# A change to a kernel

A Trainium2 kernel in raw Bass. Each change is traced through the code before it is run; then its result is given, and at the end why.

## The inputs

From the reference program:

~~~python
D_MODEL = 1024
BATCH = 1
SEQ = 256
DEPTH = 2
N_MIXERS = 3
CHUNK = 64
D_FF = 2816
LN_EPS = 1e-5
NORM_EPS = 1e-6
DN_ALPHA = (2 * DEPTH) ** 0.25
DN_BETA = (8 * DEPTH) ** -0.25
GLA_HEADS = 4
GLA_DK = D_MODEL // (2 * GLA_HEADS)
GLA_DV = D_MODEL // GLA_HEADS
GLA_KEY = GLA_HEADS * GLA_DK
GLA_VAL = GLA_HEADS * GLA_DV
GLA_RANK = 16
GLA_TAU = 16.0
GLA_SPLITS = (GLA_KEY, GLA_KEY, GLA_VAL, GLA_VAL, GLA_RANK)
RET_HEADS = 4
RET_DK = D_MODEL // RET_HEADS
RET_DV = 2 * D_MODEL // RET_HEADS
RET_KEY = RET_HEADS * RET_DK
RET_VAL = RET_HEADS * RET_DV
RET_SPLITS = (RET_KEY, RET_KEY, RET_VAL, RET_VAL)
ROPE_BASE = 10000.0
SSD_INNER = 2 * D_MODEL
SSD_HEADDIM = 64
SSD_HEADS = SSD_INNER // SSD_HEADDIM
SSD_GROUPS = 4
SSD_HPG = SSD_HEADS // SSD_GROUPS
SSD_STATE = 128
SSD_CONV = 4
SSD_CONV_DIM = SSD_INNER + 2 * SSD_GROUPS * SSD_STATE
SSD_SPLITS = (SSD_INNER, SSD_CONV_DIM, SSD_HEADS)
N_LAYERS_A = len(range(0, DEPTH, N_MIXERS))
DEPTH_2 = 1
HEAD_DIM = 64
def setup_inputs(seed=0):
    out = dict(first_inputs(seed))
    for name, value in second_inputs(seed + 1).items():
        if name != "x":
            out[name + "_2"] = value
    return out
def setup_inputs(seed=0):
    import zlib
    import numpy as np
    out = dict(_drawn_inputs(seed))
    spreads = {}
    factors = {'gla_b_gate': 5.616,
     'gla_norm_g': 8.0,
     'ret_norm_g': 24.624,
     'b_forget_2': 64.0,
     'ln1_b_2': 2.925,
     'ln2_b_2': 2.869}
    for name, (base, spread) in spreads.items():
        noise = np.random.default_rng([zlib.crc32(name.encode()), seed]).standard_normal(out[name].shape)
        drawn = base * np.exp(spread * noise) if base else spread * noise
        out[name] = __import__('jax').numpy.asarray(drawn.astype(out[name].dtype))
    for name, factor in factors.items():
        out[name] = (out[name] * factor).astype(out[name].dtype)
    return out
~~~

## The kernel

This version passes the check below. Parts that the changes do not touch are left out, as marked.

~~~python
from contextlib import ExitStack
import concourse.bass as bass
import numpy as np
from concourse import mybir
F32 = mybir.dt.float32
F32R = mybir.dt.float32r
U32 = mybir.dt.uint32
ALU = mybir.AluOpType
ACT = mybir.ActivationFunctionType
AX_X = mybir.AxisListType.X
P = 128
D = 1024
TOK = 256
TB = TOK // P
KC = D // P
NCOL = 512
TILE = 2048
POOL_COLS = 1024
RING = 3
# ... lines 20 to 22 left out
GLA_HEADS, GLA_DK, GLA_DV, GLA_RANK, GLA_TAU = 4, 128, 256, 16, 16.0
CHUNK = 64
RET_HEADS, RET_DK, RET_DV = 4, 256, 512
HEADS, HEAD_DIM = 8, 64
IDX_HEADS = 16
# ... lines 28 to 53 left out
def build(nc, io):
    ctx = ExitStack()
    with ctx:
        def sb(name, shape, dt=F32, where=ctx):
            return where.enter_context(nc.sbuf_tensor(name, shape, dt))
        def sem(name):
            return ctx.enter_context(nc.semaphore(name))
# ... lines 61 to 82 left out
        xn = sb("normalised", [P, TB, D])
        resid = sb("residual", [P, TB, D])
        ln_rows = sb("ln_rows", [P, 2, D])
        cst = sb("constants", [P, 4, P])
        ident, tri, later_of, ones = (cst[:, i, :] for i in range(4))
        squares = sb("squares", [P, D])
        bank = ctx.enter_context(nc.psum_tensor("psum", [P, 8, NCOL], F32))
        acc = bank[:, 0:4, :]
# ... lines 91 to 93 left out
        as_pair = lambda t: t.rearrange("p (a b) t -> p a (b t)", a=2)
        two = lambda t: t.rearrange("p (c t) -> p c t", c=2)
        with ExitStack() as ph:
            silu_g = sb("silu_gate", [P, 2, TOK], F32, ph)
            gate_up = sb("gate_up", [P, 4, TOK], F32, ph)
            hid = sb("hidden", [P, 4, TOK], F32, ph)
# ... lines 100 to 124 stand in the diff
        with ExitStack() as ph:
            r_qk = sb("ret_qkT", [P, 2, KC, TOK], F32, ph)
            r_v = sb("ret_v", [P, TB, 2 * D], F32R, ph)
            r_g = sb("ret_g", [P, TB, 2 * D], F32, ph)
# ... lines 129 to 134 left out
            with ExitStack() as over:
                r_cst = sb("ret_constants", [P, 2 * TOK + RET_HEADS * CAUSAL], F32, over)
# ... lines 137 to 141 left out
            r_sum = r_g[:, 0, 0:D].rearrange("p (j b t) -> p j b t", j=2, b=2)
# ... lines 143 to 145 left out
        with ExitStack() as ph:
# ... lines 147 to 149 left out
            with ExitStack() as over:
                a_p = sb("att_p", [P, HEADS, CAUSAL], F32, over)
# ... lines 152 to 175 left out
            sig = [as_pair(a_q[:, 1]), as_pair(a_k[:, 1]), squares[:, :].rearrange("p (t c) -> p t c", t=TB), a_v[:, 0]]
# ... lines 177 to 184 left out
        pair_free = [sem("pair_free0"), sem("pair_free1")]
# ... lines 186 to 195 left out
        var_ready, rstd_ready = sem("var_ready"), sem("rstd_ready")
        xn_ready, resid_ready = sem("xn_ready"), sem("resid_ready")
        rows_loaded = sem("rows_loaded")
        turned, turned_hi, operand_ready = sem("turned"), sem("turned_hi"), sem("operand_ready")
# ... lines 200 to 205 stand in the diff
        gla_loaded, ret_loaded, att_loaded = sem("gla_loaded"), sem("ret_loaded"), sem("att_loaded")
# ... lines 207 to 213 stand in the diff
        rot_ready, rope_done = sem("rot_ready"), sem("rope_done")
        rs_ready, rs_decayed = sem("rs_ready"), sem("rs_decayed")
        rs_hi, rs_split, v_split = sem("rs_hi"), sem("rs_split"), sem("v_split")
        ret_o, ret_normed = sem("ret_o"), sem("ret_normed")
# ... lines 218 to 232 left out
        pairs = [work[:, 0:2, :], work[:, 2:4, :]]
        quarter_pair = [pairs[0], pairs[0], pairs[1], pairs[0]]
        ret_hi = lambda c: r_hi2[:, c:c + 2, :] if c < KC else x_hi[:, c - KC:c - KC + 2, :]
        block_acc = lambda tb: acc[:, 2 * tb:2 * tb + 2, :]
# ... lines 237 to 243 left out
        order = ["ln1", "gla", "ln2", "ln3", "ln4", "ret", "ln5", "ln6", "mrg", "ln7"]
# ... lines 245 to 249 left out
        groups = ((1, range(0, 4)), (1, range(4, 8)), (0, range(8)))
        block_cols = lambda tb: slice(P, CAUSAL) if tb else slice(0, P)
        merge = [("gate", 0, 0), ("gate", 0, 1), ("gate", 0, 2), ("up", 0, 0), ("up", 0, 1),
# ... lines 253 to 259 stand in the diff
        ret_count = lambda u: 6 + u // 2
        pair_count = lambda u: 12 if u == 0 else (13 if u < 8 else 14) + u // 2
        block = ctx.enter_context(nc.Block())
        @block.sync
        def _(sp):
            in_parts = lambda n, parts: io["weights"][n].rearrange("p n -> (p n)").rearrange("(k p n) -> k p n", k=parts, p=P)
            first_tile, second_tile = in_parts(0, 4), in_parts(1, 2)
            def load_chunks(g):
                sp.dma_start(x_turned[:, g * NCOL:(g + 1) * NCOL], io["x_turned"][g]).then_inc(chunks_loaded[g], 16)
            def load_quarter(k):
                sp.dma_start(raw[:, 0, k * NCOL:(k + 1) * NCOL], first_tile[k]).then_inc(quarter_loaded[k] if k < 3 else weight_loaded[0], 16)
# ... lines 271 to 277 left out
            sp.dma_start(raw[:, 1, 0:D], second_tile[0]).then_inc(half_loaded, 16)
            load_chunks(3)
            sp.dma_start(raw[:, 1, D:], second_tile[1]).then_inc(weight_loaded[1], 16)
            sp.dma_start(raw[:, 2, :], io["weights"][2]).then_inc(weight_loaded[2], 16)
            sp.dma_start(ident, io["constants"][:, 0, :]).then_inc(ident_loaded, 16)
            rounds = (N_TILES - RING) // RING
            with sp.Fori(0, rounds) as i:
                for n in range(RING, 2 * RING):
                    src = io["weights"][bass.ds(sp.snap(i * RING + n), 1)].rearrange("a p n -> (a p) n")
                    sp.wait_ge(lo_split, i * RING + (n - RING + 1))
                    sp.dma_start(raw[:, n % RING, :], src).then_inc(weight_loaded[n % RING], 16)
# ... lines 289 to 298 left out
        def _(pool):
            step = [0]
            def link(ins):
                step[0] += 1
                ins.then_inc(pool_step, 1)
# ... lines 304 to 312 left out
            def split_lo_piece(n, ln):
                s = slot_of(n)
                pool.wait_ge(piece_hi, ln)
                nc.gpsimd.tensor_tensor(w_lo[:, s, 0:POOL_COLS], raw[:, s, 0:POOL_COLS], w_hi[:, s, 0:POOL_COLS].bitcast(F32),
                                        ALU.subtract).then_inc(piece_split, 1)
            def load_rows(ln):
                for j in range(2):
                    pool.dma_start(ln_rows[:, j, :], io["ln_rows"][2 * (ln - 1) + j:2 * (ln - 1) + j + 1, :]
                                   .to_broadcast([P, D])).then_inc(rows_loaded, 16)
            def residual(tb, alpha):
                nc.gpsimd.tensor_scalar(resid[:, tb, :], xn[:, tb, :], alpha, 0.0, ALU.mult, ALU.add).then_inc(resid_ready, 1)
# ... lines 324 to 382 left out
        def _(act):
# ... lines 384 to 388 left out
            def split_hi(n, i=0, first_piece=False):
                if n >= N_TILES:
                    return
                s = slot_of(n)
                act.wait_ge(weight_loaded[s], i * 16 + 16 * (n // RING + 1))
                if n >= RING:
                    act.wait_ge(weights_used, i * RING + (n - RING + 1))
                if first_piece:
                    nc.scalar.activation(w_hi[:, s, 0:POOL_COLS], raw[:, s, 0:POOL_COLS], ACT.Copy).then_inc(piece_hi, 1)
                whole = slice(POOL_COLS if first_piece else 0, 2 * D)
                nc.scalar.activation(w_hi[:, s, whole], raw[:, s, whole], ACT.Copy).then_inc(hi_split, 1)
# ... lines 400 to 409 left out
            def layer_norm(ln, end):
                for tb in range(TB):
                    act.wait_ge(mean_ready, 2 * (ln - 1) + tb + 1)
                    for b in range(2):
                        cols = slice(b * NCOL, (b + 1) * NCOL)
                        act.wait_ge(evacuated, 4 * (ln - 1) + 2 * tb + b + 1)
                        nc.scalar.activation(squares[:, cols], acc[:, 2 * tb + b, :], ACT.Square, bias=scaled_mean[:, tb, b:b + 1],
                                             scale=D ** -0.5, accum_out=moment[:, tb, b:b + 1]).then_inc(half_moment[b], 1)
                    act.wait_ge(half_moment[1], 2 * (ln - 1) + tb + 1)
                    act.wait_ge(surplus_ready, 2 * (ln - 1) + tb + 1)
                    nc.scalar.activation(ln_rstd[:, tb:tb + 1], moment[:, tb, 3:4], ACT.Identity, bias=moment[:, tb, 1:2],
                                         scale=-1.0).then_inc(var_ready, 1)
# ... lines 422 to 432 left out
            def ffn(n0, f):
# ... lines 434 to 453 left out
                def summed_step(j, i=0):
# ... lines 455 to 459 left out
                    for at, banks in halves_of(j):
                        nc.scalar.activation(gate_up[:, at:at + 2, :], against_lo(banks), ACT.Copy).then_inc(against_lo_copied, 1)
# ... lines 462 to 472 left out
            def against_lo_half(what, half, n, banks, out, scale=1.0):
                if half:
                    act.wait_ge(weights_used, n + 2)
                else:
                    act.wait_ge(half_ready, half_value(what))
                nc.scalar.activation(out, against_lo(banks), ACT.Copy, scale=scale).then_inc(wide_copied, 1)
            def unit(n, u, out, func=ACT.Copy, scale=1.0):
                split_hi(n + 3)
                act.wait_ge(weights_used, n + 2)
                src = pairs[u % 2]
                ins = nc.scalar.activation(out, src, func, scale=scale)
                ins.then_inc(pair_free[u % 2], 1)
                split_hi(n + 4)
            def quarter_hi_first(n, k):
                cols = slice(k * NCOL, (k + 1) * NCOL)
                act.wait_ge((half_loaded if k < 2 else weight_loaded[1]) if n else quarter_loaded[k] if k < 3 else weight_loaded[0], 16)
                nc.scalar.activation(w_hi[:, n, cols], raw[:, n, cols], ACT.Copy).then_inc(first_hi if k < 3 else hi_split, 1)
            def x_hi_first(g):
                act.wait_ge(chunks_loaded[g], 16)
                nc.scalar.activation(x_hi[:, 2 * g:2 * g + 2, :], x_raw[:, 2 * g:2 * g + 2, :], ACT.Copy).then_inc(x_hi_done, 1)
# ... lines 493 to 504 left out
            act.dma_start(g_gain[:, :], io["gla_gain"]).then_inc(gla_loaded, 16)
# ... lines 506 to 508 left out
            nc.scalar.activation(g_tail_parts[:, :, :], g_tail[:, :, :], ACT.Copy).then_inc(tail_hi_done, 1)
            unit(n, 0, g_v[:, :, 0:512])
            act.wait_ge(low_ready, 1)
            nc.scalar.activation(g_low[:, :], acc[:, 0, 0:TOK], ACT.Copy).then_inc(low_copied, 1)
            flat = lambda t: t.rearrange("p h t -> p (h t)")
            unit(n + 2, 1, g_v[:, :, 512:1024])
# ... lines 515 to 530 stand in the diff
                    last = nc.scalar.activation(x_hi[:, 4 * b + half:4 * b + 4:2, tb * P:(tb + 1) * P],
                                                pairs[b][:, tb, :].rearrange("p (c t) -> p c t", c=4)[:, half::2, :],
                                                ACT.Copy, scale=g_gain[:, half:half + 1])
                last.then_inc(turned_hi, 1)
            def gate_copied(u):
                act.wait_ge(pair_free[u % 2], u // 2 + 1)
                act.sem_inc(unit_copied, 1)
            def square_sums(tb):
                for h in range(GLA_HEADS):
                    act.wait_ge(gla_o, 2 * tb + h // 2 + 1)
                    src = acc[:, 2 * tb + h // 2, (h % 2) * GLA_DV:(h % 2 + 1) * GLA_DV]
                    link(nc.scalar.activation(g_junk[:, :], src, ACT.Square,
# ... lines 543 to 545 left out
            nc.scalar.activation(g_r[:, :, 0:512], pairs[0], ACT.Silu).then_inc(pair_free[0], 1)
# ... lines 547 to 554 left out
            nc.scalar.activation(g_r[:, :, 512:1024], pairs[1], ACT.Silu).then_inc(pair_free[1], 1)
# ... lines 556 to 579 left out
            for u in range(5, 8):
                unit(n, u, r_v[:, :, (u - 4) * 512:(u - 3) * 512])
                n += 2
                if u == 6:
                    act.wait_ge(rs_decayed, RET_HEADS)
                    nc.scalar.activation(s_hi, r_s, ACT.Copy).then_inc(rs_hi, 1)
            def quarter_hi(h):
                for b in range(2):
                    act.wait_ge(turned, turns["ret"] + 2 * h + b + 1)
                    nc.scalar.activation(ret_hi(4 * h + 2 * b), two(quarter_pair[h][:, b, :]), ACT.Copy).then_inc(turned_hi, 1)
            for u in range(8, 12):
# ... lines 591 to 594 left out
                nc.scalar.activation(r_g[:, :, (u - 8) * 512:(u - 7) * 512], pairs[u % 2], ACT.Silu).then_inc(pair_free[u % 2], 1)
                act.wait_ge(pair_free[u % 2], ret_count(u))
# ... lines 597 to 636 left out
            def softmax_exp(br, g):
                tb, heads = groups[g]
                act.wait_ge(max_ready, 3 * br + g + 1)
                for h in heads:
                    ins = nc.scalar.activation(a_p[:, h, block_cols(tb)], a_p[:, h, block_cols(tb)], ACT.Exp,
# ... lines 642 to 650 left out
            def stick_abs(r):
                rows = slice(4 * r, 4 * r + 4)
                act.wait_ge(sb_masked, r + 1)
                link(nc.scalar.activation(a_pt[:, rows, :], a_p[:, rows, :], ACT.Abs))
            def stick_small(r):
                rows = slice(4 * r, 4 * r + 4)
                link(nc.scalar.activation(a_pt[:, rows, :], a_pt[:, rows, :], ACT.Exp, scale=-1.0))
            def stick_ln(r):
                rows = slice(4 * r, 4 * r + 4)
# ... lines 660 to 665 left out
            def stick_exp(r):
                rows = slice(4 * r, 4 * r + 4)
                act.wait_ge(sb_t, r + 1)
                nc.scalar.activation(a_p[:, rows, :], a_p[:, rows, :], ACT.Exp).then_inc(sb_exp, 1)
            def gate(j):
# ... lines 671 to 675 left out
                ins = nc.scalar.activation(sig_of(half, b), pairs[u % 2], ACT.Sigmoid)
# ... lines 677 to 687 left out
            rows = HEAD_DIM + IDX_HEADS + HEADS
# ... lines 689 to 797 left out
        def _(dve):
# ... lines 799 to 805 left out
            def split_lo(n, i=0):
                if n >= N_TILES:
                    return
                s = slot_of(n)
                dve.wait_ge(hi_split, i * RING + (n + 1))
                nc.vector.tensor_tensor(w_lo[:, s, :], raw[:, s, :], w_hi[:, s, :].bitcast(F32),
                                        ALU.subtract).then_inc(lo_split, 1)
            def turn_lo(what, hi, lo, banks, swap=0):
                for b in banks:
                    dve.wait_ge(turned_hi, turns[what] + b + 1)
                    pair = lambda t: t[:, 2 * b:2 * b + 2, :]
# ... lines 817 to 896 left out
            def sum_half(what, half, banks, out, scale=1.0):
                dve.wait_ge(wide_copied, copied_value(what, half))
                return nc.vector.scalar_tensor_tensor(out=out, in0=against_hi(banks), scalar=scale, in1=out, op0=ALU.mult, op1=ALU.add)
            def ffn(n0, f):
                j0 = f * FFN_STEPS
                def hidden(j, up, i=0):
                    dve.wait_ge(silu_done, i * 3 + j + 1)
                    nc.vector.tensor_tensor(hid[:, 0:2, :], silu_g[:, :, :], up, ALU.mult).then_inc(hid_done, 1)
                def hidden_lo(j, slot, src, i=0):
                    dve.wait_ge(hid_hi_done, i * 3 + j + 1)
                    nc.vector.tensor_tensor(hid_lo[:, 2 * slot:2 * slot + 2, :], src,
                                            hid_hi[:, 2 * slot:2 * slot + 2, :].bitcast(F32),
                                            ALU.subtract).then_inc(hid_ready, 1)
# ... lines 910 to 913 left out
                def last_step(j, n):
                    split_lo(n + 2)
                    sum_half(f"ffn{f}", 0, pairs[0], gate_up[:, 0:2, :]).then_inc(last_gate_summed, 1)
# ... lines 917 to 942 left out
            def quarter_lo_first(n, k):
                cols = slice(k * NCOL, (k + 1) * NCOL)
                dve.wait_ge(first_hi if k < 3 else hi_split, 3 * n + k + 1 if k < 3 else n + 1)
                nc.vector.tensor_tensor(w_lo[:, n, cols], raw[:, n, cols], w_hi[:, n, cols].bitcast(F32),
                                        ALU.subtract).then_inc(first_lo if k < 3 else lo_split, 1)
            def x_lo_first(g):
                dve.wait_ge(x_hi_done, g + 1)
                part = lambda t: t[:, 2 * g:2 * g + 2, :]
                nc.vector.tensor_tensor(part(x_lo), part(x_raw), part(x_hi).bitcast(F32), ALU.subtract).then_inc(x_lo_done, 1)
# ... lines 952 to 963 left out
            def tail_lo(lo, whole, hi, count):
                dve.wait_ge(tail_hi_done, count)
                nc.vector.tensor_tensor(lo[:, :, :], whole[:, :, :], hi[:, :, :].bitcast(F32), ALU.subtract).then_inc(tail_ready, 1)
            dve.wait_ge(gla_loaded, 16 * 5)
            dve.wait_ge(tail_hi_done, 1)
# ... lines 969 to 975 stand in the diff
            dve.wait_ge(z_ready, 1)
            for h in range(GLA_HEADS):
                last = nc.vector.tensor_scalar(g_z[:, h, :], acc[:, h, 0:TOK], g_bg[:, h:h + 1], None, ALU.add)
# ... lines 979 to 984 stand in the diff
                                                op0=ALU.min, op1=ALU.subtract))
            for h in range(GLA_HEADS):
                last = nc.vector.tensor_tensor_scan(g_cum[:, h, :], block_keep, g_z[:, h, :], 0.0, ALU.mult, ALU.add)
            link(last)
            cum_b = g_cum[:, :, :].rearrange("p h (b t) -> p (h b) t", t=P)
            nc.vector.tensor_tensor(k_far, g_cum[:, :, P - 1:P].to_broadcast([P, GLA_HEADS, P]), g_cum[:, :, 0:P], ALU.subtract)
# ... lines 991 to 1011 stand in the diff
                head = lambda h: (slice(h * GLA_DV, (h + 1) * GLA_DV), acc[:, 2 * tb + h // 2, (h % 2) * GLA_DV:(h % 2 + 1) * GLA_DV],
# ... lines 1013 to 1024 stand in the diff
                dve.wait_ge(dve_step, step[0])
# ... lines 1026 to 1032 stand in the diff
                    part = lambda t: t[:, 4 * b + half:4 * b + 4:2, tb * P:(tb + 1) * P]
                    last = nc.vector.scalar_tensor_tensor(
                        out=part(x_lo), in0=pairs[b][:, tb, :].rearrange("p (c t) -> p c t", c=4)[:, half::2, :],
                        scalar=g_gain[:, half:half + 1], in1=part(x_hi).bitcast(F32), op0=ALU.mult, op1=ALU.subtract)
# ... lines 1037 to 1055 left out
            def values_lo(u, copied):
                dve.wait_ge(pair_free[u % 2], copied)
                cols = slice(max(u - 4, 0) * NCOL, (max(u - 4, 0) + 1) * NCOL)
                nc.vector.tensor_tensor(v_lo[:, :, cols], pairs[u % 2], r_v[:, :, cols].bitcast(F32), ALU.subtract).then_inc(v_split, 1)
# ... lines 1060 to 1064 left out
            for u in range(4):
                n += 2
                for j in range(2):
                    src = r_sum[:, j]
                    sum_half(f"ret{u + 1}", j, pairs[1 - j], src).then_inc(pair_free[1 - j], 1)
                    dve.wait_ge(pair_free[1 - j], u + 4 + j)
# ... lines 1071 to 1078 left out
            for u in range(5, 8):
# ... lines 1080 to 1083 left out
                if u == 6:
                    dve.wait_ge(rs_hi, 1)
                    nc.vector.tensor_tensor(s_lo, r_s, s_hi.bitcast(F32), ALU.subtract).then_inc(rs_split, 1)
                if u == 5:
                    for h in range(RET_HEADS):
                        dve.wait_ge(rs_ready, h + 1)
                        nc.vector.tensor_tensor(r_s[:, h, :], acc[:, h, 0:CAUSAL], decay[:, h, :],
                                                ALU.mult).then_inc(rs_decayed, 1)
# ... lines 1092 to 1149 left out
            def index_scores(p):
# ... lines 1151 to 1155 left out
                for b in range(2):
                    for i in range(per):
                        h = first + 2 * i + b
                        src = relu[:, p % 2, b * NCOL + i * width:b * NCOL + (i + 1) * width]
# ... lines 1160 to 1170 left out
            def logits(br, g):
# ... lines 1172 to 1180 left out
                for h in heads:
                    b, i = h % 2, (h - heads[0]) // 2
                    src = acc[:, 2 * ((g + br) % 2) + b, i * width:(i + 1) * width]
                    last = nc.vector.tensor_tensor_reduce(
                        out=a_p[:, h, cols], in0=src, in1=a_p[:, h, cols] if br == 0 else causal[:, cols],
                        scale=1.0, scalar=-3.4e38, op0=ALU.add, op1=ALU.max, accum_out=a_max[:, 0, tb, h:h + 1])
# ... lines 1187 to 1212 left out
            def stick_beta(r):
                rows = slice(4 * r, 4 * r + 4)
# ... lines 1215 to 1217 left out
            def stick_logs(r):
                rows = slice(4 * r, 4 * r + 4)
                nc.vector.tensor_tensor(a_p[:, rows, :], a_pt[:, rows, :], a_p[:, rows, :], ALU.subtract).then_inc(sb_l, 1)
            def stick_lo(r):
                dve.wait_ge(sb_hi, r + 1)
                rows = slice(4 * r, 4 * r + 4)
                nc.vector.tensor_tensor(l_lo[:, rows, :], a_p[:, rows, :], l_hi[:, :, :].bitcast(F32), ALU.subtract).then_inc(sb_lo, 1)
            def stick_sum(r):
                dve.wait_ge(sb_later, r + 1)
                rows = slice(4 * r, 4 * r + 4)
# ... lines 1228 to 1398 left out
        def _(pe):
            mm = nc.tensor.matmul
            def three(out, a_hi, a_lo, b_hi, b_lo, start, stop, between=(None, None)):
                if between[0]:
                    between[0]()
                mm(out, a_hi, b_hi, start=start, stop=False, skip_group_check=True)
                if between[1]:
                    between[1]()
                mm(out, a_hi, b_lo, start=False, stop=False, skip_group_check=True)
                return mm(out, a_lo, b_hi, start=False, stop=stop, skip_group_check=True)
# ... lines 1409 to 1418 left out
            def first_unit(n, out, what, turn_second):
                for tb in range(TB):
                    t = slice(tb * P, (tb + 1) * P)
                    for s in range(2):
# ... lines 1423 to 1436 left out
                        def hi_by_lo(last):
                            pe.wait_ge(lo_split, n + s + 1)
                            for c, cols in chunks:
                                ins = mm(out[:, tb, :], x_hi[:, c, t], w_lo[:, slot, cols], start=False,
# ... lines 1441 to 1455 left out
            def tokens_unit(n, out, i=0, between={}):
                for s in range(2):
                    slot = slot_of(n + s)
                    pe.wait_ge(lo_split, i + (n + s + 1))
                    for k in range(4):
                        c = 4 * s + k
                        if c in between:
                            between[c]()
                        cols = slice(k * NCOL, (k + 1) * NCOL)
                        for tb in range(TB):
                            t = slice(tb * P, (tb + 1) * P)
                            last = three(out[:, tb, :], x_hi[:, c, t], x_lo[:, c, t], w_hi[:, slot, cols], w_lo[:, slot, cols],
                                         c == 0, c == KC - 1)
                    last.then_inc(weights_used, 1)
            def features_unit(n, out, i=0, between={}):
# ... lines 1471 to 1497 left out
            def features_halves(n, banks, before, what, plain_second=False, between={}):
                for half in range(2):
                    before[half]()
                    plain = half and plain_second
                    for s in range(2):
                        slot, at = slot_of(n + s), 2 * (2 * half + s)
                        blocks = [(4 * s + k, b, slice(k * NCOL + (2 * half + b) * P, k * NCOL + (2 * half + b + 1) * P))
                                  for k in range(4) for b in range(2)]
                        if at in between:
                            between[at]()
                        if plain:
                            for c, b, cols in blocks:
                                last = three(banks[1][:, 0, b * TOK:(b + 1) * TOK], w_hi[:, slot, cols], w_lo[:, slot, cols],
                                             x_hi[:, c, :], x_lo[:, c, :], c == 0 and b == 0, c == KC - 1)
                        else:
                            if not half:
                                pe.wait_ge(hi_split, n + s + 1)
                            for c, b, cols in blocks:
                                mm(banks[half][:, b, :], w_hi[:, slot, cols], x_both[:, c, :, :].rearrange("p a t -> p (a t)"),
                                   start=c == 0, stop=False, skip_group_check=True)
                            if at + 1 in between:
                                between[at + 1]()
                            if not half:
                                pe.wait_ge(lo_split, n + s + 1)
                            for c, b, cols in blocks:
                                last = mm(banks[half][:, b, 0:TOK], w_lo[:, slot, cols], x_hi[:, c, :],
                                          start=False, stop=c == KC - 1, skip_group_check=True)
                        if half:
                            last.then_inc(weights_used, 1)
                        elif s:
                            last.then_inc(half_ready, 1)
# ... lines 1529 to 1581 left out
            def turn_hidden(j, cols, banks):
                pe.wait_ge(hid_done, j + 1)
                src = hid[:, :, :].rearrange("p c t -> p (c t)")
                for c in range(cols // P):
                    for tb in range(TB):
                        at = (c % 2) * TOK + tb * P
                        ins = nc.tensor.transpose(banks[:, c // 2, at:at + P], src[:, tb * cols + c * P:tb * cols + (c + 1) * P], ident)
# ... lines 1589 to 1656 left out
            for c in range(KC):
                for part in (x_hi, x_lo):
                    last = mm(acc[:, 0, 0:TOK], g_tail_parts[:, c, :], part[:, c, :], start=c == 0 and part is x_hi,
                              stop=c == KC - 1 and part is x_lo, skip_group_check=True)
            last.then_inc(low_ready, 1)
            def gate_logits():
                pe.wait_ge(low_copied, 1)
                for h in range(GLA_HEADS):
                    rows = slice(32 * h, 32 * h + 2 * GLA_RANK)
                    last = mm(acc[:, h, 0:TOK], g_wg[rows, :], g_low[rows, :], start=True, stop=True, skip_group_check=True)
                last.then_inc(z_ready, 1)
            def block_scores():
                pe.wait_ge(dec_ready, 1)
                for tb in range(TB):
                    t = slice(tb * P, (tb + 1) * P)
                    for h in range(GLA_HEADS):
                        last = mm(acc[:, 1 + tb, h * P:(h + 1) * P], g_dn[:, h, t], g_up[:, h, t],
                                  start=(h == 0), stop=True, skip_group_check=True)
                    last.then_inc(gs_ready, 1)
                for h in range(GLA_HEADS):
                    last = mm(acc[:, 0, h * P:(h + 1) * P], k_far[:, h, :], q_far[:, h, :],
# ... lines 1678 to 1708 stand in the diff
                         first=True, hooks={(0, 1, 1, 0): lambda: turn_half(1)})
            block_product(N_GLA_OUT + 2, operand_ready, lambda tb, s: turns["gla"] + 2 + tb + 1,
                         [(x_hi, x_lo, c) for c in range(4, 8)], final=2)
            normed_unit(N_FFN1, pairs[0], 2)
# ... lines 1713 to 1717 left out
            def head_scores():
                pe.wait_ge(rope_done, 8)
                for h in range(RET_HEADS):
                    for kb, cols in ((0, slice(0, TOK)), (1, slice(TOK, CAUSAL))):
                        for c in range(2):
                            last = mm(acc[:, h, cols], r_qk[:, 1, 2 * h + c, kb * P:(kb + 1) * P],
# ... lines 1724 to 1738 left out
            def turn_quarter(h):
                pe.wait_ge(mixed, 2 * TB + h + 1)
                for c in range(4):
                    for tb in range(TB):
                        at = (c % 2) * TOK + tb * P
                        ins = nc.tensor.transpose(quarter_pair[h][:, c // 2, at:at + P],
                                                  r_o[:, tb, (4 * h + c) * P:(4 * h + c + 1) * P], ident)
                    if c % 2:
                        ins.then_inc(turned, 1)
            def first_quarter():
                pe.wait_ge(pair_free[0], ret_count(10))
                turn_quarter(0)
            between = {8: {4: lambda: head_outputs(0)}, 11: {4: first_quarter}}
            for u in range(1, RET_UNITS):
                if u < 5:
                    features_halves(n + 2 * u, (pairs[1], pairs[0]), (lambda: u > 1 and pe.wait_ge(pair_free[1], u + 2),
                                                                      lambda: (pe.wait_ge(pair_free[0], u + 3),
                                                                               u == 1 and pe.wait_ge(v_split, 1))), f"ret{u}")
                    continue
                pe.wait_ge(pair_free[u % 2], ret_count(u) - 1)
# ... lines 1759 to 1788 left out
            def unit(u, kind, **between):
                await_pair(u)
                kind(n + 2 * u, pairs[u % 2], **between)
# ... lines 1792 to 1797 left out
            def turn_small():
                pe.wait_ge(small_copied, 1)
                rows = slice(HEAD_DIM, HEAD_DIM + IDX_HEADS + HEADS)
# ... lines 1801 to 1803 left out
            def dots(p):
# ... lines 1805 to 1810 left out
                for i in range(NCOL // width):
                    for b in range(2):
                        h = first + 2 * i + b
                        rows = slice(HEAD_DIM * b, HEAD_DIM * (b + 1))
# ... lines 1815 to 1828 left out
            def key_sums(g):
                tb, heads = groups[g]
                width = TOK if tb else P
                for i in range(len(heads) // 2):
                    for part in range(2):
                        for b in range(2):
                            rows = slice(HEAD_DIM * b, HEAD_DIM * b + HEADS)
# ... lines 1836 to 1839 left out
            def logits(br, g):
                tb, heads = groups[g]
                width = TOK if tb else P
                for h in heads:
                    b, i = h % 2, (h - heads[0]) // 2
                    rows = slice(HEAD_DIM * b, HEAD_DIM * (b + 1))
# ... lines 1846 to 1857 left out
            def values(br, pt):
                for h in range(HEADS):
                    rows = slice(HEAD_DIM * (h % 2), HEAD_DIM * (h % 2 + 1))
# ... lines 1861 to 1864 left out
                    last = mm(out[:, P:TOK], a_v[:, br, 1, cols], pt[:, h, TOK:CAUSAL], start=False, stop=True,
                              skip_group_check=True)
# ... lines 1867 to 1871 left out
            def stick_logits(r):
                for i in range(4):
                    h = 4 * r + i
                    rows = slice(HEAD_DIM * (h % 2), HEAD_DIM * (h % 2 + 1))
# ... lines 1876 to 1910 left out
            def turn_merged(half):
                pe.wait_ge(merged_ready, half + 1)
                for c in range(4 * half, 4 * half + 4):
                    for tb in range(TB):
                        at = (c % 2) * TOK + tb * P
                        ins = nc.tensor.transpose(work[:, (c // 2 + 2) % 4, at:at + P], merged[:, tb, c * P:(c + 1) * P], ident)
# ... lines 1917 to 2053 left out
    gla = np.concatenate([keep] + [i[:, None] <= i[None, :]] * GLA_HEADS, 1).astype(f)
# ... lines 2055 to 2064 left out
    before = np.where(np.concatenate([i[:, None] < t[None, :], i[:, None] < i[None, :]], 1), 0.0, NEG)
    att = np.stack([np.where(gap >= 0, 0.0, NEG), -gap, before], 1).astype(f)
    return square, gla, ret, att
def kernel(**inputs):
# ... lines 2069 to 2072 left out
    square, gla, ret, att = _constants()
# ... lines 2074 to 2094 left out
    io, data = {}, {}
    for name, v in arrays.items():
        data[f"in_{name}"] = np.ascontiguousarray(v)
        io[name] = nc.dram_tensor(f"in_{name}", v.shape, F32, kind="ExternalInput").ap()
    io["out"] = nc.dram_tensor("out_0", (TB, P, D), F32, kind="ExternalOutput").ap()
# ... lines 2100 to 2102 left out
~~~

## The check

Each version is built for the chip and then run in the instruction-level simulator with its race detector on. The run must end, and the outputs must be finite and agree with the reference within bounds. A version can fail by a data race, a semaphore race, a deadlock, NaN or inf, wrong values, a read of memory that it has not written, or a refusal by the build. The simulator fills memory that was never written with NaN and refuses most reads of bytes that still belong to an earlier tile.

## Change 1, to the kernel above

~~~diff
--- before.py
+++ after.py
@@ -100,25 +100,31 @@
             hid_hi = sb("hidden_hi", [P, 12, TOK], F32R, ph)
             hid_lo = sb("hidden_lo", [P, 12, TOK], F32R, ph)
         with ExitStack() as ph:
-            g_qT = sb("gla_qT", [P, GLA_HEADS, TOK], F32, ph)
-            g_kT = sb("gla_kT", [P, GLA_HEADS, TOK], F32, ph)
-            g_v = sb("gla_v", [P, TB, D], F32, ph)
+            g_qk = sb("gla_qkT", [P, 2, GLA_HEADS, TOK], F32, ph)
+            g_qT, g_kT = g_qk[:, 0], g_qk[:, 1]
+            g_o = g_qk[:, :, :, :].rearrange("p a h t -> p a (h t)")
+            g_v = sb("gla_v", [P, TB, D], F32R, ph)
             g_r = sb("gla_r", [P, TB, D], F32, ph)
-            g_z = sb("gla_z", [P, GLA_HEADS, TOK], F32, ph)
-            g_t = sb("gla_t", [P, GLA_HEADS, TOK], F32, ph)
             g_cum = sb("gla_cum", [P, GLA_HEADS, TOK], F32, ph)
             g_up = sb("gla_exp_mid", [P, GLA_HEADS, TOK], F32, ph)
             g_dn = sb("gla_exp_minus_mid", [P, GLA_HEADS, TOK], F32, ph)
             g_far = sb("gla_across", [P, GLA_HEADS, TOK], F32, ph)
             g_mid = sb("gla_from_middle", [P, GLA_HEADS, TOK], F32, ph)
-            g_s = sb("gla_scores", [P, TB + 1, GLA_HEADS, P], F32, ph)
+            g_s = sb("gla_scores", [P, TB, GLA_HEADS, P], F32, ph)
             g_tail = sb("gla_w_low", [P, KC, P], F32, ph)
             g_tail_parts = sb("gla_w_low_parts", [P, KC, P], F32R, ph)
             g_low = sb("gla_low", [P, TOK], F32, ph)
             g_wg = sb("gla_w_gate", [P, GLA_DK], F32, ph)
-            g_gain = sb("gla_gain", [P, 2], F32, ph)
             g_cst = sb("gla_constants", [P, TOK + GLA_HEADS * P], F32, ph)
             g_junk = sb("gla_junk", [P, GLA_DV], F32, ph)
+            g_v_lo = sb("gla_v_lo", [P, TB, D], F32R, ph)
+            g_s_lo = sb("gla_scores_lo", [P, TB + 1, GLA_HEADS * P], F32R, ph)
+            with ExitStack() as over:
+                g_z = sb("gla_z", [P, GLA_HEADS, TOK], F32, over)
+                g_t = sb("gla_t", [P, GLA_HEADS, TOK], F32, over)
+            g_s_hi = sb("gla_scores_hi", [P, TB + 1, GLA_HEADS * P], F32R, ph)
+            sb("past_gla_t", [P, NCOL], F32, ph)
+            g_gain = sb("gla_gain", [P, 2], F32, ph)
             block_keep = g_cst[:, 0:TOK]
             causal_mask = g_cst[:, TOK:TOK + GLA_HEADS * P]
             k_far, q_far = g_far[:, :, 0:P], g_far[:, :, P:TOK]
@@ -200,6 +206,7 @@
         silu_done, hid_done = sem("silu_done"), sem("hid_done")
         against_lo_copied, gate_summed, up_summed = sem("against_lo_copied"), sem("gate_summed"), sem("up_summed")
         hid_turned, hid_hi_done, hid_ready = sem("hid_turned"), sem("hid_hi_done"), sem("hid_ready")
+        gla_half, gv_split, gs_hi, gs_split = sem("gla_half"), sem("gv_split"), sem("gs_hi"), sem("gs_split")
         half_ready, wide_copied, last_gate_summed = sem("half_ready"), sem("wide_copied"), sem("last_gate_summed")
         dve_step, pool_step, act_step = sem("dve_step"), sem("pool_step"), sem("act_step")
         out_stored = sem("out_stored")
@@ -207,7 +214,6 @@
         low_ready, low_copied, z_ready = sem("low_ready"), sem("low_copied"), sem("z_ready")
         naz_ready, ln1p_ready, cum_ready = sem("naz_ready"), sem("ln1p_ready"), sem("cum_ready")
         exp_ready, dec_ready = sem("exp_ready"), sem("dec_ready")
-        far_copied = sem("far_copied")
         gs_ready, gs_masked = sem("gs_ready"), sem("gs_masked")
         gla_o = sem("gla_o")
         ss_ready, gate_ready, mixed = sem("ss_ready"), sem("gate_ready"), sem("mixed")
@@ -253,7 +259,7 @@
                  ("gate", 1, 0), ("gate", 1, 1), ("gate", 1, 2), ("up", 1, 0), ("up", 1, 1), ("up", 0, 2), ("up", 1, 2)]
         merge_tile = [N_MERGE + sum(2 if m[0] == "gate" else 1 for m in merge[:j]) for j in range(len(merge))]
         sig_of = lambda half, b: sig[3 if (half, b) == (1, 2) else b]
-        wide = ["ffn0", "ffn1", "ffn2", "ret1", "ret2", "ret3", "ret4", "ffn3", "sec1", "sec2", "sec8", "sec9"]
+        wide = ["ffn0", "gla2", "gla3", "ffn1", "ffn2", "ret1", "ret2", "ret3", "ret4", "ffn3", "sec1", "sec2", "sec8", "sec9"]
         half_value = lambda what: wide.index(what) + 1
         copies_of = lambda what: 1 if what.startswith("ffn") else 2
         copied_value = lambda what, half: sum(copies_of(w) for w in wide[:wide.index(what)]) + half + 1
@@ -515,16 +521,23 @@
             act.wait_ge(naz_ready, 1)
             link(nc.scalar.activation(g_t[:, :, :], g_t[:, :, :], ACT.Exp))
             nc.scalar.activation(g_t[:, :, :], g_t[:, :, :], ACT.Ln, bias=1.0).then_inc(ln1p_ready, 1)
-            unit(n + 4, 2, as_pair(g_qT[:, :, :]), scale=GLA_DK ** -0.5)
+            for half in range(2):
+                against_lo_half("gla2", half, n + 4, pairs[half], g_qT[:, 2 * half:2 * half + 2, :], GLA_DK ** -0.5)
+                split_hi(n + 7 + half)
             act.wait_ge(cum_ready, 1)
             nc.scalar.activation(k_far, k_far, ACT.Exp, scale=1.0 / GLA_TAU)
             nc.scalar.activation(q_far, g_cum[:, :, P:TOK], ACT.Exp, scale=1.0 / GLA_TAU)
             nc.scalar.activation(g_up[:, :, :], g_mid[:, :, :], ACT.Exp, scale=1.0 / GLA_TAU)
             nc.scalar.activation(g_dn[:, :, :], g_mid[:, :, :], ACT.Exp, scale=-1.0 / GLA_TAU).then_inc(exp_ready, 1)
-            unit(n + 6, 3, as_pair(g_kT[:, :, :]))
+            for half in range(2):
+                against_lo_half("gla3", half, n + 6, block_acc(half), g_kT[:, 2 * half:2 * half + 2, :])
+                split_hi(n + 9 + half)
             split_hi(n + 11)
+            for tb in range(TB):
+                act.wait_ge(gs_masked, tb + 1)
+                nc.scalar.activation(g_s_hi[:, tb, :], g_s[:, tb].rearrange("p h i -> p (h i)"), ACT.Copy).then_inc(gs_hi, 1)
             act.wait_ge(gs_ready, TB + 1)
-            nc.scalar.activation(g_s[:, TB].rearrange("p h i -> p (h i)"), acc[:, 0, :], ACT.Copy).then_inc(far_copied, 1)
+            nc.scalar.activation(g_s_hi[:, TB, :], acc[:, 0, :], ACT.Copy).then_inc(gs_hi, 1)
             def gained_hi(tb, b):
                 act.wait_ge(turned, turns["gla"] + 2 * b + tb + 1)
                 for half in range(2):
@@ -969,7 +982,14 @@
             second = lambda t: t.rearrange("p c (h s r) -> p (c h) s r", s=2, r=GLA_RANK)[:, :, 1, :]
             nc.vector.tensor_tensor(second(g_tail_parts[:, :, :]), second(g_tail[:, :, :]), second(g_tail_parts[:, :, :]).bitcast(F32),
                                     ALU.subtract).then_inc(tail_ready, 1)
+            def gla_values_lo(u):
+                dve.wait_ge(pair_free[u], 1)
+                cols = slice(u * NCOL, (u + 1) * NCOL)
+                nc.vector.tensor_tensor(g_v_lo[:, :, cols], pairs[u], g_v[:, :, cols].bitcast(F32), ALU.subtract).then_inc(gv_split, 1)
+            def gla_sum(u, half, banks, t, scale, done):
+                sum_half(f"gla{u}", half, banks, t[:, 2 * half:2 * half + 2, :], scale).then_inc(done, 1)
             split_lo(n + 3)
+            gla_values_lo(0)
             split_lo(n + 4)
             link(nc.vector.memset(g_s[:, 0:TB, :, :], 0.0))
             split_lo(n + 5)
@@ -979,6 +999,7 @@
             link(last)
             nc.vector.scalar_tensor_tensor(out=g_t[:, :, :], in0=g_z[:, :, :], scalar=-1.0, in1=g_z[:, :, :],
                                            op0=ALU.mult, op1=ALU.min).then_inc(naz_ready, 1)
+            gla_values_lo(1)
             split_lo(n + 6)
             dve.wait_ge(ln1p_ready, 1)
             link(nc.vector.scalar_tensor_tensor(out=g_z[:, :, :], in0=g_z[:, :, :], scalar=0.0, in1=g_t[:, :, :],
@@ -991,21 +1012,30 @@
             nc.vector.tensor_tensor(g_mid[:, :, :].rearrange("p h (b t) -> p (h b) t", t=P), cum_b,
                                     cum_b[:, :, CHUNK - 1:CHUNK].to_broadcast([P, TB * GLA_HEADS, P]),
                                     ALU.subtract).then_inc(cum_ready, 1)
-            for j in range(7, 10):
-                split_lo(n + j)
+            split_lo(n + 7)
+            for half in range(2):
+                gla_sum(2, half, pairs[half], g_qT, GLA_DK ** -0.5, pair_free[half])
+            split_lo(n + 8)
+            for half in range(2):
+                gla_sum(3, half, block_acc(half), g_kT, 1.0, gla_half)
             dve.wait_ge(exp_ready, 1)
-            for pair in pair_free:
+            for pair in (*pair_free, gla_half):
                 dve.wait_ge(pair, 2)
             nc.vector.tensor_tensor(k_far, g_kT[:, :, 0:P], k_far, ALU.mult)
             nc.vector.tensor_tensor(q_far, g_qT[:, :, P:TOK], q_far, ALU.mult)
             nc.vector.tensor_tensor(g_up[:, :, :], g_qT[:, :, :], g_up[:, :, :], ALU.mult)
             nc.vector.tensor_tensor(g_dn[:, :, :], g_kT[:, :, :], g_dn[:, :, :], ALU.mult).then_inc(dec_ready, 1)
-            split_lo(n + 10)
-            split_lo(n + 11)
+            split_lo(n + 9)
             for tb in range(TB):
                 dve.wait_ge(gs_ready, tb + 1)
                 nc.vector.copy_predicated(g_s[:, tb].rearrange("p h i -> p (h i)"), causal_mask.bitcast(U32),
                                           acc[:, 1 + tb, :]).then_inc(gs_masked, 1)
+            for j in range(TB + 1):
+                dve.wait_ge(gs_hi, j + 1)
+                whole = g_s[:, j].rearrange("p h i -> p (h i)") if j < TB else acc[:, 0, :]
+                nc.vector.tensor_tensor(g_s_lo[:, j, :], whole, g_s_hi[:, j, :].bitcast(F32), ALU.subtract).then_inc(gs_split, 1)
+            split_lo(n + 10)
+            split_lo(n + 11)
             def gated_output(tb):
                 count[0] += 1
                 dve.wait_ge(rstd_ready, count[0])
@@ -1013,12 +1043,12 @@
                                   rstd[:, 4 * tb + h:4 * tb + h + 1])
                 for h in range(2, 4):
                     cols, src, root = head(h)
-                    last = nc.vector.tensor_scalar(g_v[:, tb, cols], src, root, None, ALU.mult)
+                    last = nc.vector.tensor_scalar(g_o[:, tb, cols], src, root, None, ALU.mult)
                 mark(last)
                 dve.wait_ge(unit_copied, 1)
                 for h in range(2):
                     cols, src, root = head(h)
-                    last = nc.vector.scalar_tensor_tensor(out=g_v[:, tb, cols], in0=src, scalar=root, in1=g_r[:, tb, cols],
+                    last = nc.vector.scalar_tensor_tensor(out=g_o[:, tb, cols], in0=src, scalar=root, in1=g_r[:, tb, cols],
                                                           op0=ALU.mult, op1=ALU.mult)
                 last.then_inc(mixed, 1)
             def gated_rest():
@@ -1026,7 +1056,7 @@
                 dve.wait_ge(unit_copied, 2)
                 for tb in range(TB):
                     cols = slice(2 * GLA_DV, 4 * GLA_DV)
-                    nc.vector.tensor_tensor(g_v[:, tb, cols], g_v[:, tb, cols], g_r[:, tb, cols], ALU.mult).then_inc(mixed, 1)
+                    nc.vector.tensor_tensor(g_o[:, tb, cols], g_o[:, tb, cols], g_r[:, tb, cols], ALU.mult).then_inc(mixed, 1)
             def gained_lo(tb, b):
                 dve.wait_ge(turned_hi, turns["gla"] + 2 * b + tb + 1)
                 for half in range(2):
@@ -1678,31 +1708,35 @@
                               start=(h == 0), stop=True, skip_group_check=True)
                 last.then_inc(gs_ready, 1)
             def block_outputs():
-                pe.wait_ge(gs_masked, TB)
-                pe.wait_ge(far_copied, 1)
+                pe.wait_ge(gs_split, TB + 1)
                 for tb in range(TB):
                     for h in range(GLA_HEADS):
                         out = acc[:, 2 * tb + h // 2, (h % 2) * GLA_DV:(h % 2 + 1) * GLA_DV]
-                        cols = slice(h * GLA_DV, (h + 1) * GLA_DV)
-                        last = mm(out, g_s[:, tb, h, :], g_v[:, tb, cols], start=(h % 2 == 0), stop=tb == 0, skip_group_check=True)
+                        cols, rows = slice(h * GLA_DV, (h + 1) * GLA_DV), slice(h * P, (h + 1) * P)
+                        last = three(out, g_s_hi[:, tb, rows], g_s_lo[:, tb, rows], g_v[:, tb, cols], g_v_lo[:, tb, cols],
+                                     h % 2 == 0, tb == 0)
                         if tb:
-                            last = mm(out, g_s[:, TB, h, :], g_v[:, 0, cols], start=False, stop=True, skip_group_check=True)
+                            last = three(out, g_s_hi[:, TB, rows], g_s_lo[:, TB, rows], g_v[:, 0, cols], g_v_lo[:, 0, cols], False, True)
                         if h % 2:
                             last.then_inc(gla_o, 1)
             def turn_gated(tb, half):
                 pe.wait_ge(mixed, 2 * half + tb + 1)
                 for j in range(4):
                     c = 4 * half + j
-                    ins = nc.tensor.transpose(pairs[half][:, tb, j * P:(j + 1) * P], g_v[:, tb, c * P:(c + 1) * P], ident)
+                    ins = nc.tensor.transpose(pairs[half][:, tb, j * P:(j + 1) * P], g_o[:, tb, c * P:(c + 1) * P], ident)
                 ins.then_inc(turned, 1)
             def turn_half(half):
                 pe.wait_ge(pair_free[half], 3)
                 for tb in range(TB):
                     turn_gated(tb, half)
             tokens_unit(n + 2, pairs[1], between={4: gate_logits})
-            for u, between in ((2, {}), (3, {}), (4, {4: block_scores})):
-                pe.wait_ge(pair_free[u % 2], u // 2)
-                (features_unit if u < 4 else tokens_unit)(n + 2 * u, pairs[u % 2], between=between)
+            def await_values(u):
+                pe.wait_ge(pair_free[u], 1)
+                pe.wait_ge(gv_split, u + 1)
+            features_halves(n + 4, pairs, (lambda: await_values(0), lambda: await_values(1)), "gla2")
+            features_halves(n + 6, (block_acc(0), block_acc(1)), (lambda: pe.wait_ge(naz_ready, 1), lambda: None), "gla3")
+            pe.wait_ge(pair_free[0], 2)
+            tokens_unit(n + 8, pairs[0], between={4: block_scores})
             pe.wait_ge(pair_free[1], 2)
             tokens_unit(n + 10, pairs[1], between={0: block_outputs, 6: lambda: turn_half(0)})
             block_product(N_GLA_OUT, operand_ready, lambda tb, s: turns["gla"] + tb + 1, [(x_hi, x_lo, c) for c in range(4)],
~~~

### Trace

1. Hunks in diff order.
 - Buffers: g_qT and g_kT become halves of `g_qk` (viewed as `g_o`), and g_v becomes F32R. g_s shrinks to TB blocks. g_v_lo, g_s_lo and g_s_hi are new, with g_s_hi placed over g_z and g_t. g_gain moves to the end.
 - Semaphores: gla_half, gv_split, gs_hi and gs_split are added; far_copied goes.
 - `wide` gains "gla2" and "gla3".
 - ACT: q and k leave as half copies; scores are rounded into g_s_hi.
 - DVE: value residues, in-place sums, score residues, split_lo moved, gated output into g_o.
 - PE: features_halves into work banks and then acc banks, a three-way block_outputs, transposes of g_o.

2. Overlay bytes. g_z and g_t are 4*256*4 = 4096 B each, 8192 together. g_s_hi is 3*512*4 = 6144 and `past_gla_t` 2048, sum 8192, so g_gain lies past g_t. Could ACT overwrite g_z while DVE reads it? The scan is followed by `link(last)`, and the g_mid op gives `cum_ready`. ACT waits cum_ready before its exps and writes g_s_hi only after gs_masked. The last g_t read precedes the scan in DVE's strict FIFO. Ordered.

3. GLA loads against the earlier FFN phase. FFN buffers printed: 2+4+4+12+12 = 34 KiB. The new g_tail starts at 8+8+8+4+16+4 = 48 KiB, and g_wg, g_cst and g_gain come later. An early DMA into them does not meet the listed FFN buffers. Growth is about 12 KiB, to roughly 83.5 KiB; the total over all phases cannot be formed because lines are omitted. When the ret constants are loaded is also omitted.

4. Counts of `wide`. half_value("gla2") = 2 and gla3 = 3. copied_value: ffn0 is 1, gla2 is 2 and 3, gla3 is 4 and 5, ffn1 becomes 6. PE increments half_ready once per features_halves (half 0, s = 1), and ACT increments wide_copied once per half. Both match, provided ffn0 precedes GLA and ffn1 follows it, which tile 0 opening ffn0 and N_FFN1 coming after GLA output support.

5. pair_free. Pair 0: ACT `unit(n, 0, ...)` gives 1, DVE `gla_sum(2, 0, ...)` gives 2, Silu gives 3. Pair 1 goes likewise. `gla_values_lo` waits 1, the decay products wait 2, `turn_half` waits 3. Can the second increment come before a wait for 1 is meant to pass? It depends on PE's gla2, which waits `gv_split`, itself after values_lo. The third follows PE's unit, which waited for 2. Each value has one producer.

6. PSUM for gla2. Half 0 writes pairs[0] after `await_values(0)`: ACT's copy and DVE's subtraction are both finished. Half 1 writes pairs[1] after gv_split 2 while ACT reads only pairs[0]. DVE reads after `wide_copied`, so ACT has left the bank. PE re-enters pairs[0] at tokens_unit(n+8) after pair_free[0] >= 2, and pairs[1] at n+10 after >= 2. No shared bank is open to two engines.

7. PSUM for gla3 in banks 0-1 and 2-3. Those held gate logits. Does one naz_ready cover all four, with the half 1 hook empty? The four adds precede `link(last)` and the naz op, and VectorE is strict FIFO, so yes. low_copied, ACT's bank 0 read, precedes the logits. block_scores then reuses banks 0-2 after dec_ready, which follows `dve.wait_ge(pair, 2)` over gla_half; that implies both gla3 sums, and they imply both ACT copies.

8. Deadlock walk, tile base n. ACT: `split_hi(n+7)` sits after gla2 half 0's copy and needs weights_used n+5, produced by half 1, s = 0. Half 1 needs gv_split 2, which DVE issues right after naz_ready; it needs only pair_free[1] >= 1 from unit(n+2). DVE's split_lo(n+6) needs hi n+7, made at the end of that ACT unit, after tile n+3 is used. PE's half 0 needs lo n+5 and n+6, both issued before the cum chain. No cycle.
 DVE split_lo(n+7) needs ACT's split_hi(n+7), already earlier than cum_ready on ACT. ACT's raw tile n+10 needs lo of tile n+7, which precedes the gla2 sums; tile n+11 needs lo n+8, which precedes the gla3 sums.

9. Second part of the walk. Could moving split_lo(n+9) after dec_ready stall block_scores? In tokens_unit(n+8), c = 0..3 use tile n+8, and s = 1 waits lo_split n+10 before the c = 4 hook. DVE runs `split_lo(n + 9)` before its gs_ready waits, and its hi came from ACT right after gla3 half 0's copy. PE passes. ACT's `split_hi(n+11)` needs weights_used n+9, raised after c = 3, before the hook. ACT then waits gs_masked 1 and 2 and gs_ready 3; DVE then waits gs_hi 1..3. split_lo(n+10) follows, and PE's unit n+10 waits for it ahead of block_outputs. DVE needs nothing from PE in between. It closes.

10. Scores. copy_predicated writes g_s[:, tb], gs_masked releases ACT, gs_hi releases DVE, and gs_split 3 releases PE. The third block uses bank 0: ACT reads it, then DVE under gs_hi 3, then PE overwrites under `pe.wait_ge(gs_split, TB + 1)`. Banks 1 and 2 were read before gs_masked. The removed far_copied and gs_masked waits are both implied. The increment for the third gs_ready follows the k_far and q_far matmuls in `block_scores`, and the context wait for TB + 1 is unchanged.

11. block_outputs arithmetic. hi·hi + hi·lo + lo·hi goes into [128, 256] of one bank. The start flag is only on even h; the Trainium skill's PSUM page says a cleared bit makes the next unflagged write overwrite, so odd h in the other columns starts clean. No second clear falls inside a group: h even is finished before h odd, and TB terms use False. gla sums: scaled lo plus hi*scale, with 1/sqrt(128) applied to both for q; k uses 1.0.

12. g_o. Row 0 covers g_qT and row 1 g_kT, 1024 elements each. The first writes follow gla_o, hence PE, hence dec_ready, after every q and k read. Columns 512-1023 and 0-511 are all written before the transposes by mixed counts. g_o is F32 like ident, and g_v stays F32R only for the matmuls. g_v is written by `unit`, g_v_lo by DVE, and both were waited through gv_split 2. Operands: one PSUM tensor input per DVE op, legal.

13. ACT half 1 waits: against_lo_half("gla2", 1, n+4) uses weights_used n+6, tile n+5 of half 1, s = 1. For gla3 it is n+8. Correct. After the sums, DVE's own reads of g_qT and g_kT are guarded by waits on its completed increments.

14. Weighing. No fault was found. The riskiest access is g_s_hi over g_z and g_t, closed by `act.wait_ge(cum_ready, 1)`; next is the reuse of acc for gla3, closed by the naz_ready hook. What remains is in omitted lines: phase overlays after the moved offsets, and space. The forecast is that it will pass.

Verdict before the run: it passes the check (chance of passing: 84 in 100).

### Result

The version passed the check. It also gave the right result on a Trainium2 chip.

## Why change 1 passed

A near version read memory that it had not written, or went out of bounds:

~~~text
RuntimeError: Attempt to read data for sbuf tensor gla_gain (id: 57) accessed memory that's potentially conflicting with
  - gla_t (line 58, 
~~~

From that version to this one:

~~~diff
--- before.py
+++ after.py
@@ -124,4 +124,5 @@
                 g_t = sb("gla_t", [P, GLA_HEADS, TOK], F32, over)
             g_s_hi = sb("gla_scores_hi", [P, TB + 1, GLA_HEADS * P], F32R, ph)
+            sb("past_gla_t", [P, NCOL], F32, ph)
             g_gain = sb("gla_gain", [P, 2], F32, ph)
             block_keep = g_cst[:, 0:TOK]
~~~

The place most easily broken is the address of `g_gain`. `g_z` and `g_t` are 4096 B each per partition, 8192 B together, and their space is handed back when `over` closes. `g_s_hi` reuses the first 3*512*4 = 6144 B. `sb("past_gla_t", [P, NCOL], F32, ph)` fills the other 2048 B, so `g_gain` begins just past `g_t`.

In the near version that line is missing. `g_gain` then starts 6144 B in, within the second half of `g_t` (4096 to 8192). `act.dma_start(g_gain[:, :], io["gla_gain"])` fills it early. The naz op and the Exp and Ln activations write `g_t` afterwards, and `gained_hi` and `gained_lo` read the gain later still. The message names exactly this pair: a read of `gla_gain` in memory "potentially conflicting with" `gla_t`. Its list is cut off, so another conflicting tensor cannot be excluded.

The rule comes from the code's lifetimes and the message: a tensor loaded early and read late may not share bytes with one written in between. `g_s_hi` may share them, because ACT first writes it after `cum_ready` and `gs_masked`, when `g_z` and `g_t` are finished. What a chip would compute for the near version is not run.

The trace in hindsight. Step 2 decided it: 6144 + 2048 = 8192 puts `g_gain` past `g_t`, and `cum_ready` closes the reuse by `g_s_hi`. It states the gain's place without saying why it matters, which is that the gain is loaded before `g_t` is written; the near run supplies that. The counts in steps 4, 8, 9 and 13 and the 83.5 KiB of step 3 recount correctly. Steps 3 and 14 left the early loads at moved offsets, the phase overlays and the total space open on left-out lines, and step 4 assumed the tile order; the passing run raises no fault on any of these.

To carry over. When scratch tensors are moved into a region that closes early and later tensors are allocated over it, add up the bytes to see which later tensors land on the scratch. Any tensor loaded before the scratch is last written, and read after, must not share bytes with it.
